# A change to a kernel

A Trainium2 kernel in Tile for eight cores. Each change is traced through the code before it is run; then its result is given, and at the end why.

## The inputs

From the reference program:

~~~python
D_MODEL = 1024
BATCH = 1
SEQ = 1024
DEPTH = 1
MEM_LEN = 256
HEAD_DIM = 64
NSA_HEADS = 8
NSA_GROUPS = 2
NSA_HPG = NSA_HEADS // NSA_GROUPS
NSA_WIDTH = NSA_HEADS * HEAD_DIM
KV_WIDTH = NSA_GROUPS * HEAD_DIM
CMP_BLOCK = 32
CMP_STRIDE = 16
CMP_HIDDEN = 256
SLC_BLOCK = 64
SLC_TOPK = 16
WINDOW = 512
NSA_Q_BLOCK = 64
FORCE = 1e6
CONV_WIDTH = 512
CONV_KSIZE = 31
MEM_HEADS = 4
MEM_HEAD_DIM = 128
MEM_WIDTH = MEM_HEADS * MEM_HEAD_DIM
N_BRANCH = 3
D_FF = -(-8 * D_MODEL // (3 * 256)) * 256
IN_COLS = NSA_WIDTH + 6 * KV_WIDTH + 3 * NSA_HEADS + 2 * CONV_WIDTH + MEM_WIDTH + N_BRANCH * D_MODEL
RMS_EPS = 1e-6
LN_EPS = 1e-5
kernel_name = "nsa_conformer_memxattn_gated_hybrid"
_drawn_inputs = setup_float32
def setup_float32(seed: int = 0) -> dict:
    key = jax.random.key(0)
    k = jax.random.split(key, 24)
    f32 = jnp.float32
    L = DEPTH
    def nrm(kk, shape, fan_in):
        return jax.random.normal(kk, shape, f32) * (fan_in ** -0.5)
    def gain(kk, shape):
        return 1.0 + 0.02 * jax.random.normal(kk, shape, f32)
    def small(kk, shape):
        return 0.01 * jax.random.normal(kk, shape, f32)
    return {
        "x": jax.random.normal(k[0], (BATCH, SEQ, D_MODEL), f32),
        "mem": jax.random.normal(k[1], (BATCH, MEM_LEN, D_MODEL), f32),
        "norm_mix": gain(k[2], (L, D_MODEL)),
        "w_in": nrm(k[3], (L, D_MODEL, IN_COLS), D_MODEL),
        "nsa_qk_norm": gain(k[4], (L, 4, HEAD_DIM)),
        "cmp_pos": 2.0 * small(k[5], (L, 2, CMP_BLOCK, HEAD_DIM)),
        "cmp_w1": nrm(k[6], (L, 2, CMP_BLOCK * HEAD_DIM, CMP_HIDDEN), CMP_BLOCK * HEAD_DIM),
        "cmp_w2": nrm(k[7], (L, 2, CMP_HIDDEN, HEAD_DIM), CMP_HIDDEN),
        "w_nsa_out": nrm(k[8], (L, NSA_WIDTH, D_MODEL), NSA_WIDTH),
        "conv_w": nrm(k[9], (L, CONV_KSIZE, 1, CONV_WIDTH), CONV_KSIZE),
        "conv_b": small(k[10], (L, CONV_WIDTH)),
        "conv_ln_g": gain(k[11], (L, CONV_WIDTH)),
        "conv_ln_b": small(k[12], (L, CONV_WIDTH)),
        "w_conv_out": nrm(k[13], (L, CONV_WIDTH, D_MODEL), CONV_WIDTH),
        "norm_mem": gain(k[14], (L, D_MODEL)),
        "w_mem_kv": nrm(k[15], (L, D_MODEL, 2 * MEM_WIDTH), D_MODEL),
        "mem_qk_norm": gain(k[16], (L, 2, MEM_HEAD_DIM)),
        "w_mem_out": nrm(k[17], (L, MEM_WIDTH, D_MODEL), MEM_WIDTH),
        "w_out": nrm(k[18], (L, D_MODEL, D_MODEL), D_MODEL),
        "norm_ffn": gain(k[19], (L, D_MODEL)),
        "w_gate": nrm(k[20], (L, D_MODEL, D_FF), D_MODEL),
        "w_up": nrm(k[21], (L, D_MODEL, D_FF), D_MODEL),
        "w_down": nrm(k[22], (L, D_FF, D_MODEL), D_FF),
    }
def setup_float32(seed=0):
    import zlib
    import numpy as np
    out = dict(_drawn_inputs(seed))
    spreads = {}
    factors = {'norm_mix': 6.408,
     'nsa_qk_norm': 8.0,
     'cmp_pos': 31.723,
     'conv_b': 39.999,
     'conv_ln_g': 32.906,
     'conv_ln_b': 182.206,
     'norm_mem': 8.0,
     'mem_qk_norm': 8.0,
     'norm_ffn': 14.336}
    for name, (base, spread) in spreads.items():
        noise = np.random.default_rng([zlib.crc32(name.encode()), seed]).standard_normal(out[name].shape)
        drawn = base * np.exp(spread * noise) if base else spread * noise
        out[name] = __import__('jax').numpy.asarray(drawn.astype(out[name].dtype))
    for name, factor in factors.items():
        out[name] = (out[name] * factor).astype(out[name].dtype)
    return out
def setup_inputs():
    return {k: jnp.asarray(v).astype(jnp.bfloat16) for k, v in setup_float32(0).items()}
~~~

## The kernel

This version passes the check below. Parts that the changes do not touch are left out, as marked.

~~~python
from contextlib import ExitStack
import concourse.bass as bass
from concourse import mybir
from concourse.masks import make_identity
BF = mybir.dt.bfloat16
F32 = mybir.dt.float32
I32 = mybir.dt.int32
AF = mybir.ActivationFunctionType
OP = mybir.AluOpType
AX = mybir.AxisListType
G = [list(range(8))]
NEG = -1.0e30
KB = 1024
# ... lines 14 to 22 left out
def kernel(tc, ins, outs):
    nc = tc.nc
    V, A, PL, PE, SY = nc.vector, nc.scalar, nc.gpsimd, nc.tensor, nc.sync
    x_d = ins["x"][0]
    w_in = ins["w_in"][0]
    out_d = outs[0][0]
    with tc.sbuf_pool(name="sb", bufs=1) as pool, tc.psum_pool(name="tp", bufs=2) as tpp, tc.psum_pool(name="mm", bufs=2) as mmp, tc.psum_pool(name="sp", bufs=2) as sp:
        def T(name, shape, dt, off):
            return pool.tile(shape, dt, name=name, offset=off)
# ... lines 32 to 34 left out
        def N(name, shape, dt):
            sz = 4 if dt == F32 else 2
            for s in shape[1:]:
                sz *= s
            sz = (sz + 31) // 32 * 32
            t = pool.tile(shape, dt, name=name, offset=cur[0])
            cur[0] += sz
            return t
        def tps():
            return tpp.tile([128, 1024], BF, name="tpsum", tag="tp")
        def mms():
            return mmp.tile([128, 512], F32, name="mmsum", tag="mm")
        def sps():
            return sp.tile([128, 1024], F32, name="ssum", tag="s")
        F0, F1, WBR = 0, 24 * KB, 48 * KB
        WOUT, F2, F3 = 72 * KB, 88 * KB, 108 * KB
        WDB = 128 * KB
# ... lines 52 to 60 left out
        hg = N("hg", [128, 256], F32)
        hg2 = N("hg2", [128, 256], F32)
        hgb = N("hgb", [128, 4, 64], BF)
# ... lines 64 to 70 left out
        qsq = N("qsq", [128, 8, 64], F32)
        qn = N("qn", [128, 8, 64], F32)
        qhl = N("qhl", [128, 8, 128], BF)
# ... lines 74 to 81 left out
        cth = N("cth", [64, 1024], BF)
        U = N("U", [128, 1056], BF)
        Dg = N("Dg", [128, 16, 64], BF)
        dmask = N("dmask", [128, 64], BF)
        cwb = N("cwb", [128, 16], BF)
        cbB = N("cbB", [128, 64], BF)
        cn = N("cn", [128, 8, 64], F32)
        csq = N("csq", [128, 8, 64], F32)
        cy = N("cy", [128, 8, 64], BF)
        czf = N("czf", [128, 1024], F32)
        cthf = N("cthf", [128, 1024], BF)
        st = N("st", [128, 16], F32)
        stA = N("stA", [128, 8, 16], F32)
        st2 = N("st2", [128, 16], F32)
        stv = N("stv", [128, 8], F32)
        str_ = N("str", [128, 8], F32)
        kvA = N("kvA", [128, 65, 16], BF)
        kcn = N("kcn", [64, 128], F32)
        kcs = N("kcs", [64, 64], F32)
        kcd = N("kcd", [64, 2, 64], BF)
# ... lines 102 to 110 left out
        memT = N("memT", [128, 8, 256], BF)
        wmkv = N("wmkv", [128, 8, 128], BF)
        kvf = N("kvf", [128, 2, 128], F32)
        kvq = N("kvq", [128, 2, 128], F32)
        kvs = N("kvs", [128, 256], BF)
        kvall = N("kvall", [128, 8, 256], BF)
        QMQ = cur[0]
        kmT = N("kmT", [128, 4, 256], BF)
        qm = N("qm", [128, 4, 128], F32)
        qmhl = N("qmhl", [128, 4, 2, 128], BF)
# ... lines 121 to 124 left out
        mqk = N("mqk", [128, 2, 128], BF)
        gsel = N("gsel", [128, 128], F32)
        Pc = N("Pc", [128, 512], BF)
        PcT = N("PcT", [128, 1024], BF)
        msm = N("msm", [128, 40], F32)
        kvB = N("kvB", [128, 64, 16], BF)
# ... lines 131 to 134 left out
        GMO = cur[0]
        gmo = N("gmo", [128, 8, 3, 128], BF)
        QT = cur[0]
        kvr = N("kvr", [128, 8, 512], BF)
        PB = cur[0]
        Pb = [N(f"P{i}", [128, 1024], BF) for i in range(3)]
        PTb = [N(f"PT{i}", [128, 1024], BF) for i in range(3)]
        osrc = N("osrc", [128, 8, 128], BF)
        orecv = N("orecv", [128, 8, 128], BF)
        omT = N("omT", [128, 4, 128], BF)
        m3 = N("m3", [128, 1024], F32)
# ... lines 146 to 155 left out
        gk = N("gk", [128, 3, 64], F32)
        stg = N("stg", [128, 128], BF)
        stT = N("stT", [128, 96], F32)
        kcT = N("kcT", [128, 64], BF)
        vcb = N("vcb", [64, 64], BF)
        gmask = N("gmask", [128, 1], F32)
# ... lines 162 to 168 stand in the diff
        assert cur[0] <= 212800, cur[0]
# ... lines 170 to 186 stand in the diff
        SYNC = mybir.DependencyInfo(mybir.DependencyClass.Sync, mybir.DependencyReason.DATA)
        pre = []
        def preload(dst, src):
            d = SY.dma_start(out=dst, in_=src)
            if len(pre) >= 3:
                tc.add_manual_dep(d.ins, pre[-3].ins.name, SYNC, reason="few loads in flight")
            pre.append(d)
            return d
        def wcols(c0, n):
            return w_in[:, bass.ds(c0, n)].rearrange("(c p) f -> p c f", p=128)
        SY.dma_start(out=xo[:], in_=x_d[bass.ds(pid * 128, 128), :])
        SY.dma_start(out=gB[:], in_=ins["norm_mix"][0:1, :].to_broadcast([128, 1024]))
        SY.dma_start(out=mo[:], in_=ins["mem"][0][bass.ds(pid * 32, 32), :])
        SY.dma_start(out=gmB[:], in_=ins["norm_mem"][0:1, :].to_broadcast([32, 1024]))
        SY.dma_start(out=qkn[:], in_=ins["nsa_qk_norm"][0:1].to_broadcast([128, 4, 64]))
        for c0 in range(0, 8, 4):
            SY.dma_start(out=wkv[:, c0:c0 + 4, :], in_=w_in[c0 * 128:(c0 + 4) * 128, 512:1280].rearrange("(c p) f -> p c f", p=128))
        SY.dma_start(out=wq[:, :, 0:64], in_=wcols(pid * 64, 64))
        SY.dma_start(out=wq[:, :, 64:67], in_=wcols(pid * 3 + 1280, 3))
# ... lines 206 to 208 left out
        PL.tensor_scalar(out=sm[:, 0:1], in0=sm[:, 0:1], scalar1=1.0 / 1024, scalar2=1e-6, op0=OP.mult, op1=OP.add)
        pow_(sm[:, 1:2], sm[:, 0:1], 1)
        tp = tps()
        for hf in range(2):
            sl = slice(hf * 512, (hf + 1) * 512)
# ... lines 214 to 220 left out
        with tc.collective(replica_groups=G, shared_outs=[xa[:]], sems=1) as cc:
            (r,) = cc.sems
            inc = cc.remote_dma_broadcast_einops(xa[:].rearrange("p r c f -> p r (c f)"), xsrc[:].rearrange("p c f -> p (c f)"), remote_sem=r, repeat="R p f -> S p R f")
            cc.wait_inc(r, inc, acquire=[xa[:]])
        PL.memset(mdiag[:], 0.0)
        PL.affine_select(out=mdiag[:], in_=mdiag[:], compare_op=OP.is_ge, fill=NEG, base=0, pattern=[[-1, 128]], channel_multiplier=1)
        PL.memset(mwin[:], 0.0)
        PL.affine_select(out=mwin[:], in_=mwin[:], compare_op=OP.is_gt, fill=NEG, base=0, pattern=[[1, 128]], channel_multiplier=-1)
        PL.memset(mcmp[:], 0.0)
        PL.affine_select(out=mcmp[:], in_=mcmp[:], compare_op=OP.is_ge, fill=NEG, base=-31, pattern=[[128, 8], [-16, 64]], channel_multiplier=1)
        PL.memset(gmask[:], 1.0)
        PL.affine_select(out=gmask[:], in_=gmask[:], compare_op=OP.is_ge, fill=0.0, base=-31, pattern=[[0, 1]], channel_multiplier=1)
# ... lines 233 to 238 left out
        V.scalar_tensor_tensor(out=mn[:], in0=mo[:], scalar=msm[0:32, 1:2], in1=gmB[:], op0=OP.mult, op1=OP.mult)
        tp = tps()
# ... lines 241 to 243 left out
        with tc.collective(replica_groups=G, shared_outs=[mall[:]], sems=1) as cc:
            (r,) = cc.sems
            inc = cc.remote_dma_broadcast_einops(mall[:], msrc[:], remote_sem=r, repeat="R p f -> S p R f")
            cc.wait_inc(r, inc, acquire=[mall[:]])
        gates = {}
        def early(dst, src, gate_=None):
            d = preload(dst, src)
            if gate_ is not None and gates.get(id(gate_), 0) < 3:
                gates[id(gate_)] = gates.get(id(gate_), 0) + 1
                tc.add_manual_dep(d.ins, gate_.ins.name, SYNC, reason="exchange first")
# ... lines 254 to 262 left out
        SY.dma_start(out=cbB[:], in_=ins["conv_b"][0:1, :].to_broadcast([128, 64]))
# ... lines 264 to 273 left out
        V.tensor_reduce(out=sm[:, 4:8], in_=ksq[:], axis=AX.X, op=OP.add)
# ... lines 275 to 283 left out
        tp = tps()
# ... lines 285 to 291 left out
        with tc.collective(replica_groups=G, shared_outs=[kvr[:]], sems=1) as cc:
            (r,) = cc.sems
            inc = cc.remote_dma_broadcast_einops(kvr[:], kvsrc[:], remote_sem=r, rearrange="R p S f -> S p R f")
            cc.wait_inc(r, inc, acquire=[kvr[:]])
# ... lines 296 to 299 left out
        for c0 in range(0, 8, 4):
# ... lines 301 to 303 left out
        ET = mybir.EngineType
        isk = msm[:, 16:17]
# ... lines 306 to 308 left out
        V.tensor_copy(isk, msm[:, bass.ds(pidV + 8, 1)])
        lnT, cw, posT = stT[:, 16:18], stT[:, 32:48], stT[:, 64:96]
        def gather(dst, src):
            with tc.collective(replica_groups=G, shared_outs=[dst], sems=1) as cc:
                (r,) = cc.sems
                inc = cc.remote_dma_broadcast_einops(dst, src, remote_sem=r, repeat="R p f -> S p R f")
                cc.wait_inc(r, inc, acquire=[dst])
        def exchange(dst, src, own):
            with tc.collective(replica_groups=G, shared_outs=[own], sems=1) as cc:
# ... lines 318 to 325 stand in the diff
                for c in range(8):
                    PE.matmul(psv[:, t, 0:67], lhsT=xa[:, t, c, :], rhs=wq[:, c, 0:67], start=(c == 0), stop=(c == 7))
            A.activation(qsq[:], psv[:, :, 0:64], AF.Square)
            A.activation(gate[:], psv[:, :, 64:67], AF.Tanh, scale=0.5)
            tp = tps()
# ... lines 331 to 337 stand in the diff
                ps = mms()
                for c in range(8):
# ... lines 340 to 351 stand in the diff
                A.copy(U[64:128, 29 + hf * 512:29 + (hf + 1) * 512], U[0:64, sl])
            tp = tps()
# ... lines 354 to 394 stand in the diff
                        p0 = 64 * kv
                        rhs = kvB[p0:p0 + 64, :, j] if j < 16 else kvA[p0:p0 + 64, 1:65, j - 16]
                        PE.matmul(hps[kv][:, hc * 64:(hc + 1) * 64], lhsT=w1[p0:p0 + 64, j, hc * 128:(hc + 1) * 128], rhs=rhs, start=(j == 0), stop=(j == 31))
        def comp1():
            hps = cst["hps"]
            for kv in range(2):
                V.tensor_copy(msm[:, 2 + 2 * kv:4 + 2 * kv], hps[kv][:, 63:128:64])
# ... lines 402 to 425 stand in the diff
        def gm_part(b, hf):
            ps = mms()
            for c in range(8):
                PE.matmul(ps[:], lhsT=wgm[:, c, b * 128:(b + 1) * 128], rhs=xa[:, hf * 4:hf * 4 + 4, c, :], start=(c == 0), stop=(c == 7))
            A.activation(gmT[:, hf * 4:(hf + 1) * 4, b, :], ps[:].rearrange("p (s f) -> p s f", s=4), AF.Tanh, scale=0.5)
        def gm_exchange():
            exchange(gmo[:].rearrange("p r b f -> p r (b f)"), gmT[:].rearrange("p s b f -> p s (b f)"), gmo[:])
        def memq1():
            ps = mms()
            for c in range(8):
                PE.matmul(ps[:], lhsT=xsrc[:, c, :], rhs=wqm[:, c, :], start=(c == 0), stop=(c == 7))
            qmq = T("qmq", [128, 4, 128], F32, QMQ)
            A.activation(qmq[:].rearrange("p a b -> p (a b)"), ps[:], AF.Square)
# ... lines 439 to 451 stand in the diff
                    PE.transpose(tp[:, (t * 2 + i) * 128:(t * 2 + i + 1) * 128], qmhl[:, t, i, :], ident[:])
            A.copy(qmT[:].rearrange("p a b f -> p (a b f)"), tp[:])
        def mem_k():
            tp = tps()
            for h_ in range(4):
                for i in range(2):
# ... lines 458 to 481 stand in the diff
            ust[u] = [s_, None]
            if u == "mem":
                for t in range(4):
                    for i in range(2):
                        PE.matmul(s_[:, t * 256:(t + 1) * 256], lhsT=qmT[:, t, i, :], rhs=kmT[:, t, :], start=(i == 0), stop=(i == 1))
                V.tensor_reduce(out=msm[:, 32:36], in_=s_[:].rearrange("p (t f) -> p t f", t=4), axis=AX.X, op=OP.max, negate=True)
                for t in range(4):
                    A.activation(Pm[:, t, :], s_[:, t * 256:(t + 1) * 256], AF.Exp, bias=msm[:, 32 + t:33 + t], accum_out=msm[:, 36 + t:37 + t])
# ... lines 490 to 504 left out
            while a < W:
                e = min(W, (a // 512 + 1) * 512)
                PE.matmul(s_[:, a:e], lhsT=qT[:, j * 128:(j + 1) * 128], rhs=kvr[:, lo + a // 128:lo + e // 128, k0:k0 + 128], start=True, stop=False, skip_group_check=True)
                a = e
            PE.matmul(s_[:, W - 128:W], lhsT=ident[:], rhs=mdiag[:], start=False, stop=True, skip_group_check=True)
            if br == 0 and j >= 4:
# ... lines 511 to 520 stand in the diff
            if u == "mem":
                for t in range(4):
                    for i in range(2):
                        PE.transpose(tp[:, (t * 2 + i) * 128:(t * 2 + i + 1) * 128], Pm[:, t, i * 128:(i + 1) * 128], ident[:])
                V.tensor_copy(PmT[:].rearrange("p a b f -> p (a b f)"), tp[:])
                return
            if u == "cmp":
                for j in range(8):
                    PE.transpose(tp[0:64, j * 128:(j + 1) * 128], Pc[:, j * 64:(j + 1) * 64], ident[:])
                A.copy(PcT[0:64, :], tp[0:64, :])
                return
            j, br = u
            lo = max(0, j - 4) if br == 0 else 0
            W = (j + 1 - lo) * 128
            n = ust[u][1]
            for k in range(W // 128):
                PE.transpose(tp[:, k * 128:(k + 1) * 128], Pb[n % 3][:, k * 128:(k + 1) * 128], ident[:])
            if br == 0:
# ... lines 539 to 544 stand in the diff
                for t in range(4):
                    for i in range(2):
                        PE.matmul(ps[:, t * 128:(t + 1) * 128], lhsT=PmT[:, t, i, :], rhs=kvall[:, 4 + t, i * 128:(i + 1) * 128], start=(i == 0), stop=(i == 1))
                V.reciprocal(msm[:, 36:40], msm[:, 36:40])
                V.tensor_tensor(out=omn[:], in0=ps[:].rearrange("p (t f) -> p t f", t=4), in1=msm[:, 36:40].unsqueeze(2).to_broadcast([128, 4, 128]), op=OP.mult)
                return
            if u == "cmp":
                for j in range(8):
                    PE.matmul(ps[:, j * 64:(j + 1) * 64], lhsT=PcT[0:63, j * 128:(j + 1) * 128], rhs=vcb[0:63, :], start=True, stop=True)
                V.reciprocal(sc[:, 0:8], den[:, 0:8])
                V.tensor_tensor(out=sc[:, 0:8], in0=sc[:, 0:8], in1=gate[:, :, 0], op=OP.mult)
                V.tensor_tensor(out=oc[:], in0=ps[:].rearrange("p (j f) -> p j f", j=8), in1=sc[:, 0:8].unsqueeze(2).to_broadcast([128, 8, 64]), op=OP.mult)
                return
            j, br = u
            lo = max(0, j - 4) if br == 0 else 0
            W = (j + 1 - lo) * 128
            n = ust[u][1]
            col = 8 + br * 8 + j
# ... lines 563 to 569 stand in the diff
                V.scalar_tensor_tensor(out=o1[:, j, :], in0=ps[:, 0:64], scalar=sc[:, col:col + 1], in1=o1[:, j, :], op0=OP.mult, op1=OP.add)
        def mem_o():
            tp = tps()
            for t in range(4):
                PE.transpose(tp[:, t * 128:(t + 1) * 128], omn[:, t, :], ident[:])
            A.copy(omT[:].rearrange("p a f -> p (a f)"), tp[:, 0:512])
        def out_part(j0, j1):
            V.tensor_tensor(out=onat[:, j0:j1], in0=o1[:, j0:j1], in1=oc[:, j0:j1], op=OP.add)
            tp = tps()
            for t in range(j0, j1):
# ... lines 580 to 614 stand in the diff
        def ffn_load(gi):
            f0, nf = FG[gi]
            g_ = T(f"wg{gi}", [128, 8, nf * 128], BF, foff[gi])
            u_ = T(f"wu{gi}", [128, 8, nf * 128], BF, foff[gi] + nf * 2048)
            for c0 in range(0, 8, 2):
# ... lines 620 to 663 stand in the diff
            preload(wdB[:, c0:c0 + 2, :], ins["w_down"][0][1536 + c0 * 128:1536 + (c0 + 2) * 128, :].rearrange("(c p) f -> p c f", p=128))
        for c0 in range(0, 12, 2):
            preload(wdA[:, c0:c0 + 2, :], ins["w_down"][0][c0 * 128:(c0 + 2) * 128, :].rearrange("(c p) f -> p c f", p=128))
        at(QT)
# ... lines 668 to 670 left out
        ob = N("ob", [128, 1024], BF)
# ... lines 672 to 674 left out
        for c in range(8):
            for hf in range(2):
                sl = slice(hf * 512, (hf + 1) * 512)
                PE.matmul(hps_[:, sl], lhsT=mT[:, c, :], rhs=wout[:, c, sl], start=(c == 0), stop=(c == 7))
        for hf in range(2):
            sl = slice(hf * 512, (hf + 1) * 512)
            V.scalar_tensor_tensor(out=h[:, sl], in0=hps_[:, sl], scalar=0.5, in1=xo[:, sl], op0=OP.mult, op1=OP.add)
            A.activation(junk2[:, sl], h[:, sl], AF.Square, accum_out=sm[:, 16 + hf:17 + hf])
        V.tensor_tensor(out=sm[:, 18:19], in0=sm[:, 16:17], in1=sm[:, 17:18], op=OP.add)
        V.tensor_scalar(out=sm[:, 18:19], in0=sm[:, 18:19], scalar1=1.0 / 1024, scalar2=1e-6, op0=OP.mult, op1=OP.add)
        pow_(sm[:, 19:20], sm[:, 18:19], 1)
        for hf in range(2):
            sl = slice(hf * 512, (hf + 1) * 512)
# ... lines 688 to 692 left out
        actT = T("actT", [128, 22, 128], BF, GMO)
# ... lines 694 to 701 left out
        for i0 in range(0, 22, 4):
            cs_ = chunks[i0:i0 + 4]
            w_ = len(cs_) * 128
            s_ = sps()
# ... lines 706 to 712 left out
            A.activation(th[:, 0:w_], s_[:, 0:w_], AF.Tanh, scale=0.5)
            V.scalar_tensor_tensor(out=gg[:, 0:w_], in0=th[:, 0:w_], scalar=1.0, in1=s_[:, 0:w_], op0=OP.add, op1=OP.mult)
            for i, (f, gi, k) in enumerate(cs_):
                V.tensor_tensor(out=actT[:, f, :], in0=gg[:, i * 128:(i + 1) * 128], in1=s_[:, 512 + i * 128:512 + (i + 1) * 128], op=OP.mult)
        order = [c[0] for c in chunks]
# ... lines 718 to 732 stand in the diff
~~~

## The check

Each version is built for the chip and then run in the instruction-level simulator with its race detector on. The run must end, and the outputs must be finite and agree with the reference within bounds. A version can fail by a data race, a semaphore race, a deadlock, NaN or inf, wrong values, a read of memory that it has not written, or a refusal by the build. The simulator fills memory that was never written with NaN and refuses most reads of bytes that still belong to an earlier tile. Tile gives a tile its slot at its first write; tiles of one tag take their slots in the order in which the code first writes them, while other ready work may be reordered; a deadlock over slots is found when the kernel is built.

## Change 1, to the kernel above

~~~diff
--- before.py
+++ after.py
@@ -162,7 +162,7 @@
         neghalf = N("neghalf", [128, 4], F32)
         gate = N("gate", [128, 8, 3], F32)
         sm = N("sm", [128, 32], F32)
-        nw = N("nw", [128, 3, 8], F32)
+        nw = N("nw", [128, 4, 8], F32)
         nmx = N("nmx", [128, 24], F32)
         den = N("den", [128, 24], F32)
         sc = N("sc", [128, 24], F32)
@@ -170,17 +170,41 @@
         def pow_(out, in_, n, np_=128):
             PL.tensor_tensor(out=out, in0=in_, in1=neghalf[0:np_, 0:n], op=OP.pow)
         ncount = [0]
-        def rsqrt(y, xx, scale, eps):
+        def rsqrt_steps(y, xx, scale, eps):
             n = y.shape[-1]
-            k = ncount[0] % 3
+            k = ncount[0] % 4
             ncount[0] += 1
             a = nw[0:y.shape[0], k, 0:n]
-            V.tensor_scalar(out=xx, in0=xx, scalar1=scale, scalar2=eps, op0=OP.mult, op1=OP.add)
-            V.tensor_scalar(out=y.bitcast(I32), in0=xx.bitcast(I32), scalar1=-0.5, scalar2=1597463007.0, op0=OP.mult, op1=OP.add)
+            steps = [
+                lambda: V.tensor_scalar(out=xx, in0=xx, scalar1=scale, scalar2=eps, op0=OP.mult, op1=OP.add),
+                lambda: V.tensor_scalar(out=y.bitcast(I32), in0=xx.bitcast(I32), scalar1=-0.5, scalar2=1597463007.0, op0=OP.mult, op1=OP.add),
+            ]
             for _ in range(2):
-                V.scalar_tensor_tensor(out=a, in0=y, scalar=-0.5, in1=xx, op0=OP.mult, op1=OP.mult)
-                V.tensor_tensor(out=a, in0=a, in1=y, op=OP.mult)
-                V.scalar_tensor_tensor(out=y, in0=a, scalar=1.5, in1=y, op0=OP.add, op1=OP.mult)
+                steps += [
+                    lambda: V.scalar_tensor_tensor(out=a, in0=y, scalar=-0.5, in1=xx, op0=OP.mult, op1=OP.mult),
+                    lambda: V.tensor_tensor(out=a, in0=a, in1=y, op=OP.mult),
+                    lambda: V.scalar_tensor_tensor(out=y, in0=a, scalar=1.5, in1=y, op0=OP.add, op1=OP.mult),
+                ]
+            return steps
+        def rsqrt(y, xx, scale, eps):
+            for f in rsqrt_steps(y, xx, scale, eps):
+                f()
+        pend = {"V": [], "A": []}
+        def tick(e, n=1):
+            while n and pend[e]:
+                f = pend[e].pop(0)
+                if not isinstance(f, str):
+                    f()
+                    n -= 1
+        def drip(e, tag, *steps):
+            for f in steps:
+                pend[e] += f if isinstance(f, list) else [f]
+            pend[e].append(tag)
+        def need(e, tag):
+            while tag in pend[e]:
+                f = pend[e].pop(0)
+                if not isinstance(f, str):
+                    f()
         V.memset(stg[:], 0.0)
         V.memset(neghalf[:], -0.5)
         pid = SY.partition_id()
@@ -318,8 +342,10 @@
                 (r,) = cc.sems
                 inc = cc.remote_dma_broadcast_einops(dst, src, remote_sem=r, rearrange="R p S f -> S p R f")
                 cc.wait_inc(r, inc, acquire=[own])
+        cst = {}
         def mix_front():
             V.tensor_copy(memT[:].rearrange("p c (r f) -> p c r f", r=8), mall[:].rearrange("p r (c f) -> p c r f", c=8))
+            V.scalar_tensor_tensor(out=gsel[:], in0=mqk[:, 0, :], scalar=float(128 ** -0.5), in1=mqk[:, 1, :], op0=OP.mult, op1=OP.mult)
             qp = sps()
             psv = qp[:].rearrange("p (t f) -> p t f", t=8)
             for t in range(8):
@@ -331,7 +357,19 @@
             PE.transpose(tp[:, 0:96], stg[0:96, :], ident[0:96, 0:96])
             V.tensor_copy(stT[:, 16:96], tp[:, 16:96])
             V.tensor_scalar(out=cwb[:], in0=cw, scalar1=0.5, scalar2=None, op0=OP.mult)
-            V.tensor_tensor(out=Dg[:], in0=dmask[:].unsqueeze(1).to_broadcast([128, 16, 64]), in1=cwb[:].unsqueeze(2).to_broadcast([128, 16, 64]), op=OP.mult)
+            PL.tensor_tensor(out=Dg[:], in0=dmask[:].unsqueeze(1).to_broadcast([128, 16, 64]), in1=cwb[:].unsqueeze(2).to_broadcast([128, 16, 64]), op=OP.mult)
+            V.tensor_reduce(out=sm[:, 12:20], in_=qsq[:], axis=AX.X, op=OP.add)
+            drip("V", "gsel",
+                 lambda: V.tensor_scalar(out=gsel[:], in0=gsel[:], scalar1=-1.0, scalar2=isk, op0=OP.add, op1=OP.mult),
+                 lambda: V.tensor_scalar(out=sm[:, 2:4], in0=lnT, scalar1=0.5, scalar2=None, op0=OP.mult),
+                 lambda: V.tensor_scalar(out=gsel[:], in0=gsel[:], scalar1=1.0, scalar2=None, op0=OP.add),
+                 lambda: V.tensor_scalar(out=gate[:], in0=gate[:], scalar1=1.0, scalar2=0.5, op0=OP.add, op1=OP.mult),
+                 lambda: V.tensor_copy(kvA[:, 64, :], posT[:, 16:32]),
+                 lambda: V.tensor_tensor(out=gate[:, 0, 0:1], in0=gate[:, 0, 0:1], in1=gmask[:], op=OP.mult),
+                 lambda: V.tensor_copy(kvB[:, 63, :], posT[:, 0:16]))
+            for f in rsqrt_steps(sm[:, 20:28], sm[:, 12:20], 1.0 / 64, 1e-6):
+                f()
+                tick("V")
             cv = []
             for hf in range(2):
                 sl = slice(hf * 512, (hf + 1) * 512)
@@ -340,12 +378,16 @@
                     PE.matmul(ps[:], lhsT=wcv[:, c, :], rhs=xa[:, hf * 4:hf * 4 + 4, c, :], start=(c == 0), stop=(c == 7))
                 A.activation(cth[:, sl], ps[64:128, :], AF.Tanh, scale=0.5)
                 cv.append(ps)
-                if hf == 0:
-                    V.tensor_reduce(out=sm[:, 12:20], in_=qsq[:], axis=AX.X, op=OP.add)
-                    rsqrt(sm[:, 20:28], sm[:, 12:20], 1.0 / 64, 1e-6)
-                    V.tensor_tensor(out=qn[:], in0=psv[:, :, 0:64], in1=sm[:, 20:28].unsqueeze(2).to_broadcast([128, 8, 64]), op=OP.mult)
-                    V.tensor_copy(qhl[:, :, 0:64], qn[:])
-                    V.tensor_tensor(out=qhl[:, :, 64:128], in0=qn[:], in1=qhl[:, :, 0:64], op=OP.subtract)
+            V.tensor_tensor(out=qn[:], in0=psv[:, :, 0:64], in1=sm[:, 20:28].unsqueeze(2).to_broadcast([128, 8, 64]), op=OP.mult)
+            V.tensor_copy(qhl[:, :, 0:64], qn[:])
+            V.tensor_tensor(out=qhl[:, :, 64:128], in0=qn[:], in1=qhl[:, :, 0:64], op=OP.subtract)
+            mk = sps()
+            for i in range(2):
+                for c in range(8):
+                    PE.matmul(mk[:, i * 128:(i + 1) * 128], lhsT=memT[:, c, i * 128:(i + 1) * 128], rhs=wmkv[:, c, :], start=(c == 0), stop=(c == 7))
+            A.copy(kvf[:].rearrange("p a b -> p (a b)"), mk[:, 0:256])
+            for i in range(2):
+                A.activation(kvq[:, i, :], kvf[:, i, :], AF.Square, accum_out=msm[:, 18 + i:19 + i])
             for hf in range(2):
                 sl = slice(30 + hf * 512, 30 + (hf + 1) * 512)
                 V.scalar_tensor_tensor(out=U[0:64, sl], in0=cth[:, hf * 512:(hf + 1) * 512], scalar=1.0, in1=cv[hf][0:64, :], op0=OP.add, op1=OP.mult)
@@ -354,41 +396,32 @@
             for t in range(8):
                 PE.transpose(tp[:, t * 128:(t + 1) * 128], qhl[:, t, :], ident[:])
             V.tensor_copy(qT[:], tp[:])
-            ps = mms()
-            for i in range(2):
-                for c in range(8):
-                    PE.matmul(ps[:, i * 128:(i + 1) * 128], lhsT=memT[:, c, i * 128:(i + 1) * 128], rhs=wmkv[:, c, :], start=(c == 0), stop=(c == 7))
-            A.copy(kvf[:].rearrange("p a b -> p (a b)"), ps[:, 0:256])
-            for i in range(2):
-                A.activation(kvq[:, i, :], ps[:, i * 128:(i + 1) * 128], AF.Square, accum_out=msm[:, 18 + i:19 + i])
-            V.scalar_tensor_tensor(out=gsel[:], in0=mqk[:, 0, :], scalar=float(128 ** -0.5), in1=mqk[:, 1, :], op0=OP.mult, op1=OP.mult)
-            V.tensor_scalar(out=gsel[:], in0=gsel[:], scalar1=-1.0, scalar2=isk, op0=OP.add, op1=OP.mult)
-            V.tensor_scalar(out=gsel[:], in0=gsel[:], scalar1=1.0, scalar2=None, op0=OP.add)
-            rsqrt(msm[:, 20:22], msm[:, 18:20], 1.0 / 128, 1e-6)
-            V.tensor_scalar(out=msm[:, 20:22], in0=msm[:, 20:22], scalar1=-1.0, scalar2=isk, op0=OP.add, op1=OP.mult)
-            V.tensor_scalar(out=msm[:, 20:22], in0=msm[:, 20:22], scalar1=1.0, scalar2=None, op0=OP.add)
-            for i in range(2):
-                V.scalar_tensor_tensor(out=kvs[:, i * 128:(i + 1) * 128], in0=kvf[:, i, :], scalar=msm[:, 20 + i:21 + i], in1=gsel[:], op0=OP.mult, op1=OP.mult)
+            V.tensor_copy(kvA[:, 0:64, :].rearrange("p (r a) b -> p r (a b)", r=8), kvr[:, :, 256:384])
+            V.tensor_copy(kvB[:, 0:63, :], kvA[:, 0:63, :])
+            drip("V", "memkv", rsqrt_steps(msm[:, 20:22], msm[:, 18:20], 1.0 / 128, 1e-6),
+                 lambda: V.tensor_scalar(out=msm[:, 20:22], in0=msm[:, 20:22], scalar1=-1.0, scalar2=isk, op0=OP.add, op1=OP.mult),
+                 lambda: V.tensor_scalar(out=msm[:, 20:22], in0=msm[:, 20:22], scalar1=1.0, scalar2=None, op0=OP.add),
+                 [(lambda i=i: V.scalar_tensor_tensor(out=kvs[:, i * 128:(i + 1) * 128], in0=kvf[:, i, :], scalar=msm[:, 20 + i:21 + i], in1=gsel[:], op0=OP.mult, op1=OP.mult)) for i in range(2)])
+        def mem_gather():
+            need("V", "memkv")
             gather(kvall[:], kvs[:])
+        def taps():
             cps = mms()
             for t in range(8):
                 for k in range(16):
                     PE.matmul(cps[:, t * 64:(t + 1) * 64], lhsT=U[:, t * 128 + 2 * k:t * 128 + 2 * k + 128], rhs=Dg[:, k, :], start=(k == 0), stop=(k == 15))
-            V.tensor_scalar(out=gate[:], in0=gate[:], scalar1=1.0, scalar2=0.5, op0=OP.add, op1=OP.mult)
-            V.tensor_tensor(out=gate[:, 0, 0:1], in0=gate[:, 0, 0:1], in1=gmask[:], op=OP.mult)
-            V.tensor_copy(kvA[:, 0:64, :].rearrange("p (r a) b -> p r (a b)", r=8), kvr[:, :, 256:384])
-            V.tensor_copy(kvA[:, 64, :], posT[:, 16:32])
-            V.tensor_copy(kvB[:, 63, :], posT[:, 0:16])
-            V.tensor_copy(kvB[:, 0:63, :], kvA[:, 0:63, :])
-            V.tensor_tensor(out=cn[:], in0=cps[:].rearrange("p (t f) -> p t f", t=8), in1=cbB[:].unsqueeze(1).to_broadcast([128, 8, 64]), op=OP.add)
+            cst["cps"] = cps
+        def conv_stats():
+            V.tensor_tensor(out=cn[:], in0=cst["cps"][:].rearrange("p (t f) -> p t f", t=8), in1=cbB[:].unsqueeze(1).to_broadcast([128, 8, 64]), op=OP.add)
+            A.activation(csq[:], cn[:], AF.Square)
             V.tensor_reduce(out=st[:, 0:8], in_=cn[:], axis=AX.X, op=OP.add)
-            A.activation(csq[:], cn[:], AF.Square)
-            V.tensor_reduce(out=st[:, 8:16], in_=csq[:], axis=AX.X, op=OP.add)
+            drip("V", "cstat", lambda: V.tensor_reduce(out=st[:, 8:16], in_=csq[:], axis=AX.X, op=OP.add))
+        def stat_gather():
+            need("V", "cstat")
             gather(stA[:], st[:])
-        cst = {}
         def comp0():
-            cst["hps"] = [mms(), mms()]
-            hps = cst["hps"]
+            hps = [mms(), tpp.tile([128, 512], F32, name="hpsum", tag="tp")]
+            cst["hps"] = hps
             for hc in range(2):
                 for j in range(32):
                     for kv in range(2):
@@ -402,24 +435,28 @@
             for kv in range(2):
                 V.tensor_tensor(out=hg[:, kv * 128:(kv + 1) * 128].rearrange("p (a b) -> p a b", a=2), in0=hps[kv][:, 0:128].rearrange("p (a b) -> p a b", a=2),
                                 in1=msm[:, 2 + 2 * kv:4 + 2 * kv].unsqueeze(2).to_broadcast([128, 2, 64]), op=OP.add)
-            V.tensor_tensor(out=hg2[:], in0=hg[:], in1=hg[:], op=OP.mult)
-            V.tensor_scalar(out=hg2[:], in0=hg2[:], scalar1=0.044715, scalar2=1.0, op0=OP.mult, op1=OP.add)
-            V.tensor_tensor(out=hg2[:], in0=hg2[:], in1=hg[:], op=OP.mult)
+            drip("V", "gelu",
+                 lambda: V.tensor_tensor(out=hg2[:], in0=hg[:], in1=hg[:], op=OP.mult),
+                 lambda: V.tensor_scalar(out=hg2[:], in0=hg2[:], scalar1=0.044715, scalar2=1.0, op0=OP.mult, op1=OP.add),
+                 lambda: V.tensor_tensor(out=hg2[:], in0=hg2[:], in1=hg[:], op=OP.mult))
+        def comp1b():
+            need("V", "gelu")
             A.activation(hg2[:], hg2[:], AF.Tanh, scale=0.7978845608028654)
+            drip("V", "hgb", lambda: V.scalar_tensor_tensor(out=hgb[:].rearrange("p a b -> p (a b)"), in0=hg2[:], scalar=1.0, in1=hg[:], op0=OP.add, op1=OP.mult))
         def comp2():
-            V.scalar_tensor_tensor(out=hgb[:].rearrange("p a b -> p (a b)"), in0=hg2[:], scalar=1.0, in1=hg[:], op0=OP.add, op1=OP.mult)
+            need("V", "hgb")
             kcp = mms()
             for kv in range(2):
                 for hc in range(2):
                     PE.matmul(kcp[0:64, kv * 64:(kv + 1) * 64], lhsT=hgb[:, kv * 2 + hc, :], rhs=w2[:, kv, hc, :], start=(hc == 0), stop=(hc == 1))
             A.activation(kcn[:], kcp[0:64, 0:128], AF.Copy, scale=0.5)
-            A.activation(kcs[:], kcp[0:64, 0:64], AF.Square, scale=0.5, accum_out=msm[0:64, 6:7])
-        def comp3():
-            rsqrt(msm[0:64, 7:8], msm[0:64, 6:7], 1.0 / 64, 1e-6)
-            V.tensor_copy(vcb[:], kcn[:, 64:128])
-            V.scalar_tensor_tensor(out=kcd[:], in0=kcn[:, 0:64].unsqueeze(1).to_broadcast([64, 2, 64]), scalar=msm[0:64, 7:8],
-                                   in1=gk[0:64, 0, :].unsqueeze(1).to_broadcast([64, 2, 64]), op0=OP.mult, op1=OP.mult)
+            A.activation(kcs[:], kcn[:, 0:64], AF.Square, accum_out=msm[0:64, 6:7])
+            drip("V", "kcd", rsqrt_steps(msm[0:64, 7:8], msm[0:64, 6:7], 1.0 / 64, 1e-6),
+                 lambda: V.tensor_copy(vcb[:], kcn[:, 64:128]),
+                 lambda: V.scalar_tensor_tensor(out=kcd[:], in0=kcn[:, 0:64].unsqueeze(1).to_broadcast([64, 2, 64]), scalar=msm[0:64, 7:8],
+                                                in1=gk[0:64, 0, :].unsqueeze(1).to_broadcast([64, 2, 64]), op0=OP.mult, op1=OP.mult))
         def comp4():
+            need("V", "kcd")
             tp = tps()
             PE.transpose(tp[:, 0:64], kcd[:].rearrange("p a f -> p (a f)"), ident[0:64, 0:64])
             A.copy(kcT[:], tp[:, 0:64])
@@ -439,13 +476,15 @@
             A.copy(qm[:].rearrange("p a b -> p (a b)"), ps[:])
             cst["qmq"] = qmq
         def memq2():
-            V.tensor_reduce(out=msm[:, 24:28], in_=cst["qmq"][:], axis=AX.X, op=OP.add)
-            rsqrt(msm[:, 28:32], msm[:, 24:28], 1.0 / 128, 1e-6)
             bc = msm[:, 28:32].unsqueeze(2).to_broadcast([128, 4, 128])
-            V.tensor_tensor(out=qm[:], in0=qm[:], in1=bc, op=OP.mult)
-            V.tensor_copy(qmhl[:, :, 0, :], qm[:])
-            V.tensor_tensor(out=qmhl[:, :, 1, :], in0=qm[:], in1=qmhl[:, :, 0, :], op=OP.subtract)
+            qmq = cst["qmq"]
+            drip("V", "memq", lambda: V.tensor_reduce(out=msm[:, 24:28], in_=qmq[:], axis=AX.X, op=OP.add),
+                 rsqrt_steps(msm[:, 28:32], msm[:, 24:28], 1.0 / 128, 1e-6),
+                 lambda: V.tensor_tensor(out=qm[:], in0=qm[:], in1=bc, op=OP.mult),
+                 lambda: V.tensor_copy(qmhl[:, :, 0, :], qm[:]),
+                 lambda: V.tensor_tensor(out=qmhl[:, :, 1, :], in0=qm[:], in1=qmhl[:, :, 0, :], op=OP.subtract))
         def memq3():
+            need("V", "memq")
             tp = tps()
             for t in range(4):
                 for i in range(2):
@@ -458,24 +497,46 @@
                     PE.transpose(tp[:, (h_ * 2 + i) * 128:(h_ * 2 + i + 1) * 128], kvall[:, h_, i * 128:(i + 1) * 128], ident[:])
             V.tensor_copy(kmT[:].rearrange("p a f -> p (a f)"), tp[:])
         def convln1():
-            V.tensor_reduce(out=st2[:], in_=stA[:].rearrange("p r s -> p s r"), axis=AX.X, op=OP.add)
-            V.tensor_scalar(out=st2[:], in0=st2[:], scalar1=1.0 / 512, scalar2=None, op0=OP.mult)
-            V.tensor_tensor(out=stv[:], in0=st2[:, 0:8], in1=st2[:, 0:8], op=OP.mult)
-            V.tensor_tensor(out=stv[:], in0=st2[:, 8:16], in1=stv[:], op=OP.subtract)
-            rsqrt(str_[:], stv[:], 1.0, 1e-5)
-            V.tensor_scalar(out=sm[:, 2:4], in0=lnT, scalar1=0.5, scalar2=None, op0=OP.mult)
-            V.scalar_tensor_tensor(out=st2[:, 8:16], in0=st2[:, 0:8], scalar=-1.0, in1=str_[:], op0=OP.mult, op1=OP.mult)
+            drip("V", "ln",
+                 lambda: V.tensor_reduce(out=st2[:], in_=stA[:].rearrange("p r s -> p s r"), axis=AX.X, op=OP.add),
+                 lambda: V.tensor_scalar(out=st2[:], in0=st2[:], scalar1=1.0 / 512, scalar2=None, op0=OP.mult),
+                 lambda: V.tensor_tensor(out=stv[:], in0=st2[:, 0:8], in1=st2[:, 0:8], op=OP.mult),
+                 lambda: V.tensor_tensor(out=stv[:], in0=st2[:, 8:16], in1=stv[:], op=OP.subtract),
+                 rsqrt_steps(str_[:], stv[:], 1.0, 1e-5),
+                 lambda: V.scalar_tensor_tensor(out=st2[:, 8:16], in0=st2[:, 0:8], scalar=-1.0, in1=str_[:], op0=OP.mult, op1=OP.mult))
         def convln2():
-            for t in range(8):
-                A.activation(cy[:, t, :], cn[:, t, :], AF.Identity, scale=str_[:, t:t + 1], bias=st2[:, 8 + t:9 + t])
+            need("V", "ln")
+            drip("A", "cy", [(lambda t=t: A.activation(cy[:, t, :], cn[:, t, :], AF.Identity, scale=str_[:, t:t + 1], bias=st2[:, 8 + t:9 + t])) for t in range(8)])
         def convln3():
+            need("A", "cy")
             tp = tps()
             for t in range(8):
                 PE.transpose(tp[64:128, t * 128:(t + 1) * 128], cy[:, t, :], ident[:])
             A.activation(czf[64:128, :], tp[64:128, :], AF.Identity, scale=sm[64:128, 2:3], bias=sm[64:128, 3:4])
-            A.activation(cthf[64:128, :], czf[64:128, :], AF.Tanh)
+            drip("A", "cth", [(lambda h_=h_: A.activation(cthf[64:128, h_ * 512:(h_ + 1) * 512], czf[64:128, h_ * 512:(h_ + 1) * 512], AF.Tanh)) for h_ in range(2)])
         def convln4():
-            V.scalar_tensor_tensor(out=osrc[64:128].rearrange("p s f -> p (s f)"), in0=cthf[64:128, :], scalar=1.0, in1=czf[64:128, :], op0=OP.add, op1=OP.mult)
+            need("A", "cth")
+            for h_ in range(2):
+                sl = slice(h_ * 512, (h_ + 1) * 512)
+                V.scalar_tensor_tensor(out=osrc[64:128].rearrange("p s f -> p (s f)")[:, sl], in0=cthf[64:128, sl], scalar=1.0, in1=czf[64:128, sl], op0=OP.add, op1=OP.mult)
+            exchange(orecv[64:128], osrc[64:128], orecv[64:128])
+        def conv_pack():
+            cpk = cst["cpk"]
+            A.copy(cpk[0:64], orecv[64:128, 0:8:2, :])
+            V.tensor_copy(cpk[64:128], orecv[64:128, 1:8:2, :])
+        def pre_merge(b, hf):
+            cpk, ctmp = cst["cpk"], cst["ctmp"]
+            wt, xt = (wmo, omT) if b == 2 else (wco, cpk)
+            ps = mms()
+            for f in range(4):
+                fs = slice((hf * 4 + f) * 128, (hf * 4 + f + 1) * 128)
+                for c in range(4):
+                    PE.matmul(ps[:, f * 128:(f + 1) * 128], lhsT=wt[:, c, fs], rhs=xt[:, c, :], start=(c == 0), stop=(c == 3))
+            sl = slice(hf * 512, (hf + 1) * 512)
+            dst = m3[:, sl] if b == 2 else ctmp[:, hf, :]
+            V.scalar_tensor_tensor(out=dst.rearrange("p (r f) -> p r f", r=4), in0=gmo[:, hf * 4:hf * 4 + 4, b, :], scalar=1.0, in1=ps[:].rearrange("p (r f) -> p r f", r=4), op0=OP.add, op1=OP.mult)
+            if b == 1:
+                V.tensor_tensor(out=m3[:, sl], in0=m3[:, sl], in1=ctmp[:, hf, :], op=OP.add)
         ust = {}
         def unit_a(u):
             s_ = sps()
@@ -511,10 +572,12 @@
                 PE.matmul(s_[:, 0:128], lhsT=ident[:], rhs=mwin[:], start=False, stop=True, skip_group_check=True)
             col = 8 + br * 8 + j
             V.tensor_reduce(out=nmx[:, col:col + 1], in_=s_[:, 0:W], axis=AX.X, op=OP.max, negate=True)
+            tick("V", 2)
             n = un[0]
             un[0] += 1
             ust[u][1] = n
             A.activation(Pb[n % 3][:, 0:W], s_[:, 0:W], AF.Exp, bias=nmx[:, col:col + 1], accum_out=den[:, col:col + 1])
+            tick("A", 3)
         un = [0]
         def unit_b(u):
             tp = tps()
@@ -539,6 +602,7 @@
                 A.copy(PTb[n % 3][:, 0:W], tp[:, 0:W])
             else:
                 V.tensor_copy(PTb[n % 3][:, 0:W], tp[:, 0:W])
+            tick("V", 1)
         def unit_c(u):
             ps = mms()
             if u == "mem":
@@ -563,7 +627,9 @@
             V.reciprocal(sc[:, col:col + 1], den[:, col:col + 1])
             for k in range(W // 128):
                 PE.matmul(ps[:, 0:64], lhsT=PTb[n % 3][:, k * 128:(k + 1) * 128], rhs=kvr[:, lo + k, 448 - br * 64:512 - br * 64], start=(k == 0), stop=(k == W // 128 - 1))
+            tick("V", 1)
             V.tensor_tensor(out=sc[:, col:col + 1], in0=sc[:, col:col + 1], in1=gate[:, j, 2 - br:3 - br], op=OP.mult)
+            tick("V", 2)
             if br == 0:
                 V.tensor_scalar(out=o1[:, j, :], in0=ps[:, 0:64], scalar1=sc[:, col:col + 1], scalar2=None, op0=OP.mult)
             else:
@@ -580,35 +646,6 @@
                 PE.transpose(tp[0:64, (t - j0) * 128:(t - j0 + 1) * 128], onat[:, t, :], ident[:])
             V.tensor_copy(osrc[0:64, j0:j1].rearrange("p s f -> p (s f)"), tp[0:64, 0:(j1 - j0) * 128])
         units = [(3, 0), (3, 1), (2, 0), (2, 1), (7, 0), (7, 1), (6, 0), (6, 1), "mem", (5, 0), (5, 1), "cmp", (4, 0), (4, 1), (1, 0), (1, 1), (0, 0), (0, 1)]
-        fill = {
-            0: [comp1],
-            1: [comp2],
-            2: [memq1],
-            3: [comp3, memq2],
-            4: [comp4, memq3, lambda: gm_part(2, 0)],
-            5: [mem_k, convln1],
-            6: [convln2, lambda: gm_part(2, 1)],
-            7: [convln3],
-            8: [lambda: gm_part(1, 0), convln4],
-            9: [lambda: gm_part(1, 1)],
-            10: [mem_o, lambda: gm_part(0, 0)],
-            11: [lambda: gm_part(0, 1), gm_exchange],
-            16: [lambda: out_part(2, 8)],
-        }
-        with tc.manual_schedule(engines={ET.PE, ET.DVE, ET.Activation}):
-            mix_front()
-            comp0()
-            unit_a(units[0])
-            unit_a(units[1])
-            for i, u in enumerate(units):
-                unit_b(u)
-                if i + 2 < len(units):
-                    unit_a(units[i + 2])
-                for f in fill.get(i, []):
-                    f()
-                unit_c(u)
-            out_part(0, 2)
-        exchange(orecv[:], osrc[:], orecv[:])
         FG = [(0, 6), (6, 6), (12, 5), (17, 5)]
         foff = [F0, F1, F2, F3]
         wg, wu = [None] * 4, [None] * 4
@@ -620,44 +657,74 @@
                 for t_, w_ in ((g_, "w_gate"), (u_, "w_up")):
                     preload(t_[:, c0:c0 + 2, :], ins[w_][0][c0 * 128:(c0 + 2) * 128, f0 * 128:(f0 + nf) * 128].rearrange("(c p) f -> p c f", p=128))
             wg[gi], wu[gi] = g_, u_
-        wout = T("wout", [128, 8, 1024], BF, WOUT)
+        def late_tiles():
+            cst["cpk"] = T("cpk", [128, 4, 128], BF, WDB)
+            cst["ctmp"] = T("ctmp", [128, 2, 512], F32, WDB + 1 * KB)
+        g = lambda b, hf: lambda: gm_part(b, hf)
+        p = lambda b, hf: lambda: pre_merge(b, hf)
+        fill = {
+            0: [mem_gather, conv_stats, comp0],
+            1: [comp1, memq1, stat_gather],
+            2: [memq2, comp1b, g(2, 0)],
+            3: [comp2, g(2, 1)],
+            4: [lambda: ffn_load(2), convln1, g(1, 0)],
+            5: [memq3, mem_k],
+            6: [comp4, convln2, g(1, 1)],
+            7: [g(0, 0)],
+            8: [convln3],
+            9: [g(0, 1)],
+            10: [late_tiles, gm_exchange, convln4, mem_o],
+            13: [p(2, 0)],
+            14: [p(2, 1)],
+            15: [conv_pack, lambda: out_part(4, 8)],
+            16: [p(1, 0), lambda: out_part(2, 4)],
+            17: [p(1, 1)],
+        }
+        wmo = T("wmo", [128, 4, 1024], BF, WOUT)
+        wco = T("wco", [128, 4, 1024], BF, WOUT + 8 * KB)
+        for c0 in range(0, 4, 2):
+            preload(wmo[:, c0:c0 + 2, :], ins["w_mem_out"][0][c0 * 128:(c0 + 2) * 128, :].rearrange("(c p) f -> p c f", p=128))
+        for c0 in range(0, 4, 2):
+            preload(wco[:, c0:c0 + 2, :], ins["w_conv_out"][0][c0 * 128:(c0 + 2) * 128, :].rearrange("(c p) f -> p c f", p=128))
+        with tc.manual_schedule(engines={ET.PE, ET.DVE, ET.Activation}):
+            mix_front()
+            ffn_load(3)
+            unit_a(units[0])
+            unit_a(units[1])
+            taps()
+            for i, u in enumerate(units):
+                unit_b(u)
+                if i + 2 < len(units):
+                    unit_a(units[i + 2])
+                for f in fill.get(i, []):
+                    f()
+                unit_c(u)
+            out_part(0, 2)
+        exchange(orecv[0:64], osrc[0:64], orecv[0:64])
+        wout = T("wout", [128, 8, 1024], BF, WBR)
+        wns = T("wns", [128, 4, 1024], BF, WBR + 16 * KB)
+        for c0 in range(0, 4, 2):
+            preload(wns[:, c0:c0 + 2, :], ins["w_nsa_out"][0][c0 * 128:(c0 + 2) * 128, :].rearrange("(c p) f -> p c f", p=128))
         for c0 in range(0, 8, 2):
             preload(wout[:, c0:c0 + 2, :], ins["w_out"][0][c0 * 128:(c0 + 2) * 128, :].rearrange("(c p) f -> p c f", p=128))
-        ffn_load(3)
-        ffn_load(2)
+        ffn_load(0)
+        ffn_load(1)
         gff = T("gff", [128, 1024], BF, XSRC)
         preload(gff[:], ins["norm_ffn"][0:1, :].to_broadcast([128, 1024]))
-        wncv = T("wncv", [128, 8, 1024], BF, WBR)
-        wmo = T("wmo", [128, 4, 1024], BF, WBR + 16 * KB)
-        for c0 in range(0, 4, 2):
-            preload(wmo[:, c0:c0 + 2, :], ins["w_mem_out"][0][c0 * 128:(c0 + 2) * 128, :].rearrange("(c p) f -> p c f", p=128))
-        for c0 in range(0, 8, 4):
-            preload(wncv[0:64, c0:c0 + 4], ins["w_nsa_out"][0][c0 * 64:(c0 + 4) * 64, :].rearrange("(c p) f -> p c f", p=64))
-            preload(wncv[64:128, c0:c0 + 4], ins["w_conv_out"][0][c0 * 64:(c0 + 4) * 64, :].rearrange("(c p) f -> p c f", p=64))
-        ffn_load(0)
-        ffn_load(1)
-        m1 = T("m1", [128, 1024], F32, PB)
-        m2 = T("m2", [128, 1024], F32, PB + 4096)
+        m2 = T("m2", [128, 1024], F32, PB)
         mT = T("mT", [128, 8, 128], BF, PB + 8192)
-        pm = sps()
-        for f in range(8):
-            for c in range(4):
-                PE.matmul(pm[:, f * 128:(f + 1) * 128], lhsT=wmo[:, c, f * 128:(f + 1) * 128], rhs=omT[:, c, :], start=(c == 0), stop=(c == 3))
-        V.scalar_tensor_tensor(out=m3[:].rearrange("p (r f) -> p r f", r=8), in0=gmo[:, :, 2, :], scalar=1.0, in1=pm[:].rearrange("p (r f) -> p r f", r=8), op0=OP.add, op1=OP.mult)
+        V.tensor_copy(orecv[64:128, 0:8:2, :], orecv[0:64, 1:8:2, :])
+        s_ = sps()
         for hf in range(2):
-            s_ = sps()
-            for f in range(4):
-                fs = slice((hf * 4 + f) * 128, (hf * 4 + f + 1) * 128)
-                for c in range(8):
-                    PE.matmul(s_[:, f * 128:(f + 1) * 128], lhsT=wncv[0:64, c, fs], rhs=orecv[0:64, c, :], start=(c == 0), stop=(c == 7))
-                    PE.matmul(s_[:, 512 + f * 128:512 + (f + 1) * 128], lhsT=wncv[64:128, c, fs], rhs=orecv[64:128, c, :], start=(c == 0), stop=(c == 7))
+            for f in range(hf * 4, hf * 4 + 4):
+                fs = slice(f * 128, (f + 1) * 128)
+                for c in range(4):
+                    PE.matmul(s_[:, fs], lhsT=wns[:, c, fs], rhs=orecv[:, 2 * c, :], start=(c == 0), stop=(c == 3))
             sl = slice(hf * 512, (hf + 1) * 512)
             r4 = slice(hf * 4, hf * 4 + 4)
             v4 = lambda ap: ap.rearrange("p (r f) -> p r f", r=4)
-            V.scalar_tensor_tensor(out=v4(m1[:, sl]), in0=gmo[:, r4, 1, :], scalar=1.0, in1=v4(s_[:, 512:1024]), op0=OP.add, op1=OP.mult)
-            V.scalar_tensor_tensor(out=v4(m2[:, sl]), in0=gmo[:, r4, 0, :], scalar=1.0, in1=v4(s_[:, 0:512]), op0=OP.add, op1=OP.mult)
-            V.tensor_tensor(out=m1[:, sl], in0=m1[:, sl], in1=m3[:, sl], op=OP.add)
-            V.tensor_tensor(out=mT[:, r4, :], in0=v4(m1[:, sl]), in1=v4(m2[:, sl]), op=OP.add)
+            V.scalar_tensor_tensor(out=v4(m2[:, sl]), in0=gmo[:, r4, 0, :], scalar=1.0, in1=v4(s_[:, sl]), op0=OP.add, op1=OP.mult)
+            V.tensor_tensor(out=mT[:, r4, :], in0=v4(m2[:, sl]), in1=v4(m3[:, sl]), op=OP.add)
         wdA = T("wdA", [128, 12, 1024], BF, WBR)
         wdB = T("wdB", [128, 10, 1024], BF, WDB)
         for c0 in range(0, 10, 2):
@@ -718,15 +785,20 @@
         oall = T("oall", [128, 8, 1024], BF, WOUT)
         NQ = 4
         QW = 1024 // NQ
-        for q in range(NQ):
-            sl = slice(q * QW, (q + 1) * QW)
-            ps = mms()
-            for i, f in enumerate(order):
-                wd_ = wdA[:, f, sl] if f < 12 else wdB[:, f - 12, sl]
-                PE.matmul(ps[:, 0:QW], lhsT=actT[:, f, :], rhs=wd_, start=(i == 0), stop=(i == 21))
-            V.scalar_tensor_tensor(out=ob[:, sl], in0=ps[:, 0:QW], scalar=0.5, in1=h[:, sl], op0=OP.mult, op1=OP.add)
-            with tc.collective(replica_groups=G, shared_outs=[oall[:, :, sl]], sems=1) as cc:
-                (r,) = cc.sems
-                inc = cc.remote_dma_broadcast_einops(oall[:, :, sl], ob[:, sl], remote_sem=r, repeat="R p f -> S p R f")
-                cc.wait_inc(r, inc, acquire=[oall[:, :, sl]])
-            SY.dma_start(out=out_d[:, sl].rearrange("(r p) f -> p r f", r=8), in_=oall[:, :, sl])
+        with tc.collective(replica_groups=G, shared_outs=[oall[:]], sems=NQ) as cc:
+            incs = []
+            def finish(q):
+                sl = slice(q * QW, (q + 1) * QW)
+                cc.wait_inc(cc.sems[q], incs[q], acquire=[oall[:, :, sl]])
+                SY.dma_start(out=out_d[:, sl].rearrange("(r p) f -> p r f", r=8), in_=oall[:, :, sl])
+            for q in range(NQ):
+                sl = slice(q * QW, (q + 1) * QW)
+                ps = mms()
+                for i, f in enumerate(order):
+                    wd_ = wdA[:, f, sl] if f < 12 else wdB[:, f - 12, sl]
+                    PE.matmul(ps[:, 0:QW], lhsT=actT[:, f, :], rhs=wd_, start=(i == 0), stop=(i == 21))
+                V.scalar_tensor_tensor(out=ob[:, sl], in0=ps[:, 0:QW], scalar=0.5, in1=h[:, sl], op0=OP.mult, op1=OP.add)
+                incs.append(cc.remote_dma_broadcast_einops(oall[:, :, sl], ob[:, sl], remote_sem=cc.sems[q], repeat="R p f -> S p R f"))
+                if q:
+                    finish(q - 1)
+            finish(NQ - 1)
~~~

### Trace

1. Hunks in order.
 - `nw` grows from 3 to 4 rows: 96 to 128 bytes per partition.
 - `rsqrt` becomes a list of closures. New FIFOs `pend["V"]` and `pend["A"]`, with `tick`, `drip`, `need`.
 - `mix_front`: `gsel` moves up, `Dg` goes to GpSimd, memory K/V matmuls move to an "s" tile `mk`; `taps`, `conv_stats`, `mem_gather`, `stat_gather` are split off.
 - `comp0`: second `hps` tile takes tag "tp".
 - comp, memq and convln work is dripped. `orecv` is exchanged in two partition halves. `conv_pack` and `pre_merge` are new.
 - `fill` is redrawn. `wmo`/`wco` load at WOUT before the loop, `ffn_load(3)` and `ffn_load(2)` move earlier, `cpk`/`ctmp` sit at WDB, `wout`/`wns` at WBR.
 - The output uses one collective with four semaphores.

2. FIFO mechanics. `drip` appends the closures and then a string; `tick` drops strings without counting them. For "gsel", 7 closures meet 8 ticks: trips 1 to 7 each run one, and trip 8 pops the string on an empty remainder. Could a closure bind a loop variable late? The comprehensions carry `i=i`, `t=t`, `h_=h_`, and the rsqrt closures use only `a`, `y`, `xx`, fixed per call. Binding is sound.

3. Could two rsqrt chains share a row of `nw`? The V list is FIFO, so "memkv" empties before "kcd" or "memq" starts. The q chain interleaves only with the closures of the "gsel" drip (gsel, `sm[:, 2:4]`, gate and kv copies), none of which touches `nw`.

4. Does each dripped value exist before its reader is traced? `kvs`: `need("V", "memkv")` precedes the gather. `st[:, 8:16]`: `need("V", "cstat")`. `hg2`: "gelu" in `comp1b`; `hgb`: "hgb" in `comp2`; `kcd` and `vcb`: "kcd" in `comp4`. `qmhl`: "memq"; `str_`/`st2`: "ln"; `cy`: "cy"; `cthf`: "cth". All nine have a gate.

5. Unit readers. "mem" is index 8, so its `unit_a` runs at i=6 ahead of that fill; `memq3, mem_k` ran at i=5. "cmp" is index 11: `unit_a` at i=9, `comp4` at i=6. `omn` is written by `unit_c` at i=8, and `mem_o` is at 10. All six `gm_part` calls (2, 3, 4, 6, 7, 9) precede `gm_exchange` at 10.

6. `out_part(4, 8)` at i=15: `unit_c` has finished indices 0 to 14, and (4,1) is index 13; `oc` came at 11. `out_part(2, 4)` at 16 uses indices 0 to 3. `out_part(0, 2)` follows the loop. Every row of `osrc[0:64]` is written before the second exchange.

7. `qmq` aliases `kmT` at QMQ. Its only V reader is the first "memq" closure, flushed by `memq3`, which precedes `mem_k` in fill 5. The alias is read before it is overwritten.

8. PSUM slots under the fixed order. Tag "mm": cv0, cv1, cps, hps0, c0, memq1. `cps` needs a cv slot, and both are read by the `U` writes inside `mix_front`. At i=0, `conv_stats` reads `cps` before `comp0`, so c0 can take that slot. At i=1, `comp1` reads hps0 before `memq1` asks for it.
 Tag "tp": b0, hpsum, b1. b0 is copied out inside `unit_b(0)`, so b1 has a slot while hpsum waits for `comp1`. Tag "s": qp, mk, unit 0, unit 1; qp's last reader (`qn`) and mk's (`A.copy(kvf...)`) are in `mix_front`. No dripped closure reads PSUM: kvq now reads `kvf`, kcs reads `kcn`. No slot cycle appears.

9. PSUM sizes: hpsum is 512 × 4 = 2048 bytes, tps 1024 × 2 = 2048. The Trainium skill says a `first_mm` clears the whole bank's bits in its quadrants; the two `hc` groups of one `hps[kv]` run one after the other, and the two kv row tiles sit in separate banks. `mk` and `pre_merge` groups are also sequential.

10. Operands. `PL.tensor_tensor` for `Dg` reads only SBUF, so the rule that GpSimd has no PSUM port is kept. `pre_merge` has one PSUM input (`ps`) beside `gmo`. `convln4` has both inputs starting at partition 64. `V.tensor_copy(orecv[64:128, ...], orecv[0:64, ...])` has a single input.

11. Values. `cpk` column c holds rank 2c below and 2c+1 above; `wco` chunk c holds rows c·128 onward, that is, 64-row blocks 2c and 2c+1. The same pairing holds for `wns` with `orecv[:, 2 * c, :]` after the copy. That copy overwrites conv data which `conv_pack` read at 15. b=2 writes `m3` at 13 and 14, b=1 adds at 16 and 17, b=0 is added into `mT`. The sum matches the old one.

12. Addresses. `wout` is 16 KB at 48 KB and `wns` 8 KB at 64 KB, ending at 72 KB. `wdA` is 24 KB at the same WBR, and its preloads stand in the code before `rhs=wout[:, c, sl]`. Is `wout` overwritten before that read? Previously `wout` had WOUT to itself, so this overlap is new. Tile's release of a tile depends on all its accessors, and a tile gets its place at first write; `wdA`'s first write must therefore await the `wout` matmuls. `wout` claims the bytes first, since its preloads come earlier and the `pre[-3]` edges chain them ahead. Those matmuls need `mT`, `wout` and PSUM, not `wdA`, and they lie outside `manual_schedule`. Late loading results, not a cycle.

13. Early placements. `cpk` (1 KB) and `ctmp` (4 KB) at WDB come after the last `gm_part`. The previous holders of WOUT, F2, F3 and WDB are on left-out lines and are not guessed at; release-based placement would make such loads wait, and nothing printed shows a manual-order reader behind them. The space total cannot be formed; growth is 32 bytes.

14. Exchanges. `orecv[64:128]` and `orecv[0:64]` are disjoint, each with its own collective and `acquire` before reads. The final block uses `cc.sems[q]` once per quarter, so no increment can meet another quarter's wait. `oall` at WOUT follows the last `wmo`/`wco` reads. Each `finish(q - 1)` acquires the slice before the SY store.

15. Weighing. No printed line shows a missing writer, a shared semaphore or a slot cycle. The riskiest new access is the read of `wout` at WBR with `wdA` traced earlier over the same bytes; it is closed by the release that waits for `rhs=wout[:, c, sl]`. Next come the hidden layout lines and ordinary work inside one open collective. The forecast is a pass, with G or D the likeliest alternative.

Verdict before the run: it passes the check (chance of passing: 72 in 100).

### Result

The version passed the check.

## Why change 1 passed

A near version deadlocked:

~~~text
concourse.bass_interp.DeadlockException: Deadlock detected!
Tile mmsum_835 (needed by I-837, InstMatmult from kernel.py::629) is waiting for a slot of tag 'mm' of pool 'mm' (bufs=2); all of that tag's slots are held by mmsum_702, mmsum_703.
If the tiles on a line above must be live at the same time, raise bufs= for their tag or give some of them another tag.
Core 0, ins I-838, InstMatmult from kernel.py::629 deadlocked waiting for instruction I-837, InstMatmult from kernel.py::629 to start in instruction I-838
Core 0, ins I-839, InstMatmult from kernel.py::629 deadlocked waiting for instruction I-838, InstMatmult from kernel.py::629 to start in instruction I-839
[cut]
~~~

From that version to this one:

~~~diff
--- before.py
+++ after.py
@@ -421,6 +421,6 @@
             gather(stA[:], st[:])
         def comp0():
-            cst["hps"] = [mms(), mms()]
-            hps = cst["hps"]
+            hps = [mms(), tpp.tile([128, 512], F32, name="hpsum", tag="tp")]
+            cst["hps"] = hps
             for hc in range(2):
                 for j in range(32):
@@ -664,5 +664,5 @@
         p = lambda b, hf: lambda: pre_merge(b, hf)
         fill = {
-            0: [mem_gather, comp0, conv_stats],
+            0: [mem_gather, conv_stats, comp0],
             1: [comp1, memq1, stat_gather],
             2: [memq2, comp1b, g(2, 0)],
~~~

The riskiest place was PSUM tag 'mm', with two slots in an order fixed by `tc.manual_schedule`. `comp0` fills both tiles of `hps` in fill 0. Their reader is `comp1`, in fill 1, and `unit_c(units[0])` calls `mms()` between them.

In the near version `[mms(), mms()]` takes both slots. The message says `mmsum_835` waits while `mmsum_702` and `mmsum_703` hold every slot of 'mm'. It gives no line for the holders, but its numbers fit one reading only. The near version has the same line numbers as the passing one, and there line 629 is the `PTb` matmul of `unit_c`. If tiles and instructions share one count, 702 and 703 are the back-to-back `[mms(), mms()]`, the 128 matmuls of `comp0` take 704 to 831, and `conv_stats` takes 832 to 834. Then come tile 835, the reciprocal and I-837. So the holders are the `hps` pair, and the waiting matmul is that of `unit_c(units[0])`. That matmul needs a slot which `comp1` would free, but DVE reaches `comp1` only after the reads of `unit_c(units[0])`, which need the matmul.

`tpp.tile([128, 512], F32, name="hpsum", tag="tp")` moves one tile off 'mm'. `unit_c(units[0])` then gets the slot of `cps`, which `conv_stats` reads. Tag 'tp' keeps one free slot for `unit_b(units[1])`.

The swap of `comp0` and `conv_stats` would not have been enough alone: the `hps` pair would still hold both slots at `unit_c(units[0])`.

The deciding rule comes from the message: a tile waits while all slots of its tag are held.

The kernel before the change also had `[mms(), mms()]`; `0: [comp1],` protected it, since that fill ran before `unit_c(units[0])`. The deadlock was found while building, so no program of the near version reached a chip.

The trace in hindsight. The forecast was right. Step 8 decided it: it listed 'mm' as cv0, cv1, cps, hps0, c0, memq1, and noted that "b1 has a slot while hpsum waits for `comp1`". It did not say that two 'mm' tiles for `hps` would close a cycle, but its count rules that out here.

Step 12 is false where it says "Previously `wout` had WOUT to itself": `oall` stood at WOUT in the earlier kernel as well, as an unchanged line of the last hunk shows. Step 2 is inexact where it says that the rsqrt closures use only `a`, `y` and `xx`: the first also uses `scale` and `eps`, which are fixed per call too, so its conclusion stands.

The pass settles, for the simulator, the `wout`/`wdA` overlap of step 12 and the early loads of step 13, which rested on left-out lines for the previous holders. It also settles ordinary work inside the one open collective of step 15.

To carry over. When a fixed issue order delays the reader of a PSUM tile, list in order every tile of that tag first written before the reader. If the held tiles fill all `bufs`, another is asked for in between, and the readers that would free a slot come only after work that needs the new tile, the order deadlocks.
